# A change to a kernel

A Trainium2 kernel in raw Bass for eight cores. Each change is traced through the code before it is run; then its result is given, and at the end why.

## The inputs

From the reference program:

~~~python
D_MODEL = 1024
BATCH = 8
SEQ = 4096
DEPTH = 1
MLSTM_HEADS = 4
MLSTM_DIM = D_MODEL
MLSTM_HEAD_DIM = MLSTM_DIM // MLSTM_HEADS
MLSTM_CHUNK = 64
CONV_WIDTH = 3
SGU_DIM = D_MODEL
SGU_GROUPS = 8
SGU_GROUP_DIM = SGU_DIM // SGU_GROUPS
SGU_CHUNK = 128
FF_DIM = 4 * D_MODEL
N_BRANCH = 2
N_GATE_ROWS = 4
F_BIAS_LO = 3.0
F_BIAS_HI = 6.0
EPS = 1e-6
IN_SIZES = (2 * MLSTM_DIM, MLSTM_DIM, MLSTM_DIM, SGU_DIM, SGU_DIM, N_BRANCH * D_MODEL, N_GATE_ROWS * MLSTM_HEADS)
D_IN = 2 * MLSTM_DIM + MLSTM_DIM + MLSTM_DIM + SGU_DIM + SGU_DIM + N_BRANCH * D_MODEL + N_GATE_ROWS * MLSTM_HEADS
kernel_name = 'hybrid_mlstm_sgu_block'
def setup_inputs(seed: int = 0) -> dict:
    key = jax.random.key(seed)
    ks = jax.random.split(key, 20)
    D = D_MODEL
    H = MLSTM_HEADS
    nrm = jax.random.normal
    f32 = jnp.float32
    x = nrm(ks[0], (BATCH, SEQ, D), f32)
    c = nrm(ks[1], (BATCH, D), f32)
    w_ada = nrm(ks[2], (DEPTH, D, 6 * D), f32) * (0.5 * D ** -0.5)
    b_ada = 0.01 * nrm(ks[3], (DEPTH, 6 * D), f32)
    norm1_g = 1.0 + 0.01 * nrm(ks[4], (DEPTH, D), f32)
    norm2_g = 1.0 + 0.01 * nrm(ks[5], (DEPTH, D), f32)
    w_in = nrm(ks[6], (DEPTH, D, D_IN), f32) * D ** -0.5
    f_lin = jnp.linspace(F_BIAS_LO, F_BIAS_HI, H, dtype=f32)
    zeros_h = jnp.zeros((H,), f32)
    b_if = jnp.stack([zeros_h, f_lin, zeros_h, f_lin])[None] + 0.1 * nrm(ks[7], (DEPTH, N_GATE_ROWS, H), f32)
    conv_w = nrm(ks[8], (DEPTH, CONV_WIDTH, 2 * MLSTM_DIM), f32) * CONV_WIDTH ** -0.5
    conv_b = 0.01 * nrm(ks[9], (DEPTH, 2 * MLSTM_DIM), f32)
    mh_g = 1.0 + 0.01 * nrm(ks[10], (DEPTH, MLSTM_DIM), f32)
    ln_v_g = 1.0 + 0.01 * nrm(ks[11], (DEPTH, SGU_DIM), f32)
    ln_v_b = 0.01 * nrm(ks[12], (DEPTH, SGU_DIM), f32)
    w_s = nrm(ks[13], (DEPTH, SGU_GROUPS, SGU_CHUNK, SGU_CHUNK), f32) * SGU_CHUNK ** -0.5
    b_s = 1.0 + 0.1 * nrm(ks[14], (DEPTH, SGU_GROUPS, SGU_CHUNK), f32)
    w_out = nrm(ks[15], (DEPTH, D, D), f32) * D ** -0.5
    w1 = nrm(ks[16], (DEPTH, D, FF_DIM), f32) * D ** -0.5
    w2 = nrm(ks[17], (DEPTH, FF_DIM, D), f32) * FF_DIM ** -0.5
    normf_g = 1.0 + 0.01 * nrm(ks[18], (D,), f32)
    return {'x': x, 'c': c, 'w_ada': w_ada, 'b_ada': b_ada, 'norm1_g': norm1_g, 'norm2_g': norm2_g,
            'w_in': w_in, 'b_if': b_if, 'conv_w': conv_w, 'conv_b': conv_b, 'mh_g': mh_g,
            'ln_v_g': ln_v_g, 'ln_v_b': ln_v_b, 'w_s': w_s, 'b_s': b_s, 'w_out': w_out,
            'w1': w1, 'w2': w2, 'normf_g': normf_g}
~~~

## The kernel

This version passes the check below. Parts that the changes do not touch are left out, as marked.

~~~python
import numpy as np
import ml_dtypes
from contextlib import ExitStack
import concourse.bass as bass
import concourse.mybir as mybir
from concourse.bass_utils import run_bass_kernel_spmd
F32 = mybir.dt.float32
BF16 = mybir.dt.bfloat16
ALU = mybir.AluOpType
AF = mybir.ActivationFunctionType
D = 1024
S = 4096
NT = 32
# ... lines 14 to 18 left out
PAIRS = ((2, 3), (0, 1), (4, 5))
GROUP = {V: 2, U: 0, M: 4}
# ... lines 21 to 38 left out
SLOTS = ((0, 1, 2, 3, 4, 5, 6, 7), (8, 9, 7, 6, 5, 4, 3, 2), (1, 0, 2, 3, 4, 5, 6, 7), (9, 8, 7, 6, 5, 4, 3, 2))
NG = S // 256
# ... lines 41 to 55 left out
                at[bank] = key
    return out, at
# ... lines 58 to 67 stand in the diff
    return 4 * m - 2 + s_ + 1 if m else s_ + 1
def f1_bank(q):
    return (0, 1, 3)[q % 3] if q >= 4 else q % 2
def build_program(debug=False):
    nc = bass.Bass("TRN2", target_bir_lowering=False)
    def din(name, shape, dt=F32):
        return nc.dram_tensor(name, list(shape), dt, kind="ExternalInput").ap()
# ... lines 75 to 82 left out
    w_gt = din("w_gt", [128, 128])
# ... lines 84 to 91 left out
    wsT = din("wsT", [128, 1024])
# ... lines 93 to 101 left out
    mod_d = nc.dram_tensor("mod_d", [6 * D], F32, kind=sk).ap()
# ... lines 103 to 111 left out
    with es:
        arena = es.enter_context(nc.sbuf_tensor("arena", [128, ARENA_WORDS], F32))
        ps_all = es.enter_context(nc.psum_tensor("ps", [128, 4096], F32))[:, :]
        banks = [ps_all[:, i * 512:(i + 1) * 512] for i in range(8)]
        def sem(name):
            return es.enter_context(nc.semaphore(name))
        def view(off, shape, dt=F32):
            n = int(np.prod(shape[1:]))
            nb = (n * (4 if dt == F32 else 2) + 31) // 32 * 32
            ap = arena[:, off // 4:(off + nb) // 4]
            if dt != F32:
                ap = ap.bitcast(dt)
            ap = ap[:, 0:n]
            if len(shape) == 3:
                ap = ap.rearrange("p (a b) -> p a b", a=shape[1], b=shape[2])
            return ap
        def bank_bf(i):
            return banks[i][:, :].bitcast(BF16)
        ident = view(0, [128, 128], BF16)
        neghalf = view(256, [128, 8])
        n2gs = view(288, [128, 8])
        sm4 = view(320, [128, 256])
        A2p = view(1344, [128, 8])
# ... lines 135 to 148 left out
        wss = view(121024, [128, 8, 128], BF16)
# ... lines 150 to 153 left out
        wg = view(160448, [128, 8, 16], BF16)
# ... lines 155 to 211 left out
        mxi = [view(o, [128, D], BF16) for o in (71872, 73920)]
        h2t = view(80256, [128, D], BF16)
        xg = [[view(112256, [128, D]), view(47296, [128, D])], [view(97920, [128, D]), view(165888, [128, D])]]
        mT = view(169984, [128, 8, 256], BF16)
# ... lines 216 to 221 stand in the diff
        g2s = view(157312, [128, D])
        nfs = view(1408, [128, D])
        w1p = [[view(o, [128, 8, 512], BF16)] for o in (102016, 116352, 124544, 132736, 14528, 6336, 193536)]
# ... lines 225 to 231 stand in the diff
            return p_[kc // w][:, kc % w, (ft % 4) * 128:(ft % 4 + 1) * 128]
        def w2t(ft, hh):
# ... lines 234 to 236 left out
        cst0, cst1, cst2 = sem("const0_in"), sem("const1_in"), sem("const2to7_in")
# ... lines 238 to 244 stand in the diff
        wo_cast, w12_cast = sem("wo_cast"), sem("w12_cast")
        wqkv_in = [sem(f"wqkv{n}_in") for n in range(3)]
        wog_in = sem("wog_in")
        mhs_in = [sem(f"mhs{n}_in") for n in range(2)]
        hf_out = [sem(f"hf{n}_out") for n in range(2)]
        hfi_in = [sem(f"hfi{n}_in") for n in range(3)]
# ... lines 251 to 260 stand in the diff
        act_ld, act_sq, act_cp, act_cast = [sem("act_" + n) for n in ("ld", "sq", "cp", "cast")]
        dve_ws, dve_row, dve_nv, dve_mul, dve_add, dve_cast, dve_bn, dve_ln, dve_vn, dve_b6, dve_y = [
            sem("dve_" + n) for n in ("ws", "row", "nv", "mul", "add", "cast", "bn", "ln", "vn", "b6", "y")]
        pool_ms, pool_rs, pool_mul, pool_add, pool_rs2 = [sem("pool_" + n) for n in ("ms", "rs", "mul", "add", "rs2")]
        act_ge, act_gx, act_gu, dve_ge, dve_gu, pe_gc = [sem(n) for n in ("act_ge", "act_gx", "act_gu", "dve_ge", "dve_gu", "pe_gc")]
        pe_z, pe_hl, pe_v, pe_s, pe_nF, pe_nB, pe_dF, pe_dB, pe_og = [
            sem("pe_" + n) for n in ("z", "hl", "v", "s", "nF", "nB", "dF", "dB", "og")]
        act_zc, act_sl, act_vB, act_cF, act_cB, act_hf, act_tg, act_tgs, act_qq = [
            sem("act_" + n) for n in ("zc", "sl", "vB", "cF", "cB", "hf", "tg", "tgs", "qq")]
        dve_hl, dve_cv, dve_vF, dve_P, dve_hF, dve_hB, dve_den, dve_hs, dve_mx, dve_kt = [
            sem("dve_" + n) for n in ("hl", "cv", "vF", "P", "hF", "hB", "den", "hs", "mx", "kt")]
# ... lines 272 to 279 stand in the diff
            def _(h):
                def ada(kc):
                    wi = wia[kc]
                    h.wait_ge(wad_in[wi], 32 if kc == 7 else 16)
                    for j in range(4):
                        mm = h.matmul(banks[0][32 * j:32 * j + 1, 0:512], cact[:, kc:kc + 1], wad[wi][:, j * 512:(j + 1) * 512],
                                      start=kc == 0, stop=kc == 7)
                    mm.then_inc(pe_ada, 1)
# ... lines 288 to 297 left out
                def hT_tr(i):
# ... lines 299 to 307 left out
                    for kc in range(8):
                        mm = h.transpose(bank_bf(7)[:, kc * 128:(kc + 1) * 128], xh[i % 2][:, kc * 128:(kc + 1) * 128], ident)
                    mm.then_inc(pe_tr, 1)
                def proj(kind, i):
# ... lines 312 to 316 left out
                    for hh in range(2):
                        if n >= 3:
                            h.wait_ge(act_ev, 2 * (n - 3) + hh + 1)
                        for kc in range(8):
                            mm = h.matmul(banks[PAIRS[n % 3][hh]][:, 0:512], hTt(kc, i), wsgu4[:, GROUP[kind] + hh, kc, :],
                                          start=kc == 0, stop=kc == 7)
                        mm.then_inc(pe_pj, 1)
                def mix(i, rnd):
                    if rnd == 0:
                        h.wait_ge(dve_vn, i + 1)
                    if i == 0:
                        h.wait_ge(dve_ws, 2)
# ... lines 329 to 331 left out
                    for g8 in range(4 * rnd, 4 * rnd + 4):
                        mm = h.matmul(banks[6][:, (g8 % 4) * 128:(g8 % 4 + 1) * 128], wss[:, g8, :],
                                      vn[bufs(i)[0]][:, g8 * 128:(g8 + 1) * 128], start=True, stop=True)
# ... lines 335 to 341 stand in the diff
                    mm.then_inc(pe_b6, 1)
                def mod(n):
                    h.wait_ge(wst_in, 16 * (n + 1))
                    h.wait_ge(dve_b6, USE6["m", n])
                    for kc in range(8):
                        for j in range(4):
                            mm = h.matmul(banks[6][32 * j:32 * j + 1, 0:128], cact[:, kc:kc + 1], wst[:, kc, j * 128:(j + 1) * 128],
                                          start=kc == 0, stop=kc == 7)
                    mm.then_inc(pe_b6, 1)
                def gate_sums(j):
# ... lines 352 to 354 left out
                    if j == 0:
                        h.wait_ge(cst1, 16)
                        h.wait_ge(act_tr, NT)
# ... lines 358 to 375 left out
                def halo_ends(hd, k):
# ... lines 377 to 379 left out
                    for c_ in range(2):
                        for kc in range(8):
                            mm = h.matmul(z[:, c_ * 14:(c_ + 1) * 14].rearrange("p (b n) -> p b n", b=7),
# ... lines 383 to 386 left out
                def qk(n):
# ... lines 388 to 397 left out
                    for kc in range(8):
                        mm = h.matmul(banks[n % 2][:, 0:512], wqkv[ct // 2][:, kc, (ct % 2) * 128:(ct % 2 + 1) * 128], hT4[:, b, kc, :],
                                      start=kc == 0, stop=kc == 7)
                    mm.then_inc(pe_z, 1)
                def v(B, pr):
# ... lines 403 to 405 left out
                    for j in range(2):
                        for kc in range(8):
                            mm = h.matmul(z[:, j * 256:(j + 1) * 256], hTt(kc, 4 * (B % 8) + 2 * pr + j), wqkv[2][:, kc, :],
                                          start=kc == 0, stop=kc == 7)
                    mm.then_inc(pe_v, 1)
                def kT_tr(B):
# ... lines 412 to 414 left out
                    for c_ in range(4):
                        for j in range(2):
                            mm = h.transpose(zb[:, c_ * 256 + j * 128:c_ * 256 + (j + 1) * 128], kTb[B % 2][:, j, c_ * 128:(c_ + 1) * 128], ident)
                    mm.then_inc(pe_tr, 1)
                def s(B):
# ... lines 420 to 422 left out
                    for c_ in range(4):
                        cs = slice(c_ * 128, (c_ + 1) * 128)
                        for j in range(2):
                            mm = h.matmul(z[:, cs], kTb[B % 2][:, j, cs], q[:, j, cs], start=j == 0, stop=j == 1)
# ... lines 427 to 446 left out
                def dC_F(t):
# ... lines 448 to 461 left out
                    for j in range(2):
                        mm = h.matmul(banks[6 + j][:, 0:257], ktS[SLOTS[hF][i // 4]][:, c_, j * 128:(j + 1) * 128], vF[B % 2][:, c_, 0:257],
# ... lines 464 to 480 left out
                def dC_B(t):
# ... lines 482 to 488 left out
                    for j in range(2):
                        mm = h.matmul(banks[6 + j][:, 0:257], ktS[sl][:, c_, j * 128:(j + 1) * 128], vB[sl][:, c_, 0:257], start=True, stop=True)
                    mm.then_inc(pe_dB, 1)
                def og(t):
# ... lines 493 to 499 left out
                    wo = wog3 if tB >= 96 else wog
# ... lines 501 to 535 stand in the diff
                        h.wait_ge(dve_cv, 2 * (126 + q) + 2)
                    elif q == 5:
                        h.wait_ge(act_tg, 128)
# ... lines 539 to 545 stand in the diff
                    for kc in range(8):
                        mm = h.matmul(banks[f1_bank(q)][:, 0:256], w1t(ft, kc), h2T[(15 - n) % 2][:, kc, :], start=kc == 0, stop=kc == 7)
                    mm.then_inc(pe_f1, 1)
                def ffn2(q):
                    n, ft = q // 32, q % 32
                    h.wait_ge(dve_f, q + 1)
                    for s_ in range(2):
                        for hh in range(2):
                            if ft == 0 and n == 0:
                                h.wait_ge((act_hf, dve_hs, dve_hB, dve_hB)[2 * s_ + hh], (128, 128, 124, 124)[2 * s_ + hh])
                            elif ft == 0 and s_ == 0:
                                h.wait_ge(dve_ev2, 2 * (n - 1) + hh + 1)
                            elif ft == 0:
                                h.wait_ge(act_ev, 192 + 2 * (n - 1) + hh + 1)
                            mm = h.matmul(banks[4 + 2 * s_ + hh][:, 0:512], fT[q % 4][:, s_ * 128:(s_ + 1) * 128], w2t(ft, hh),
                                          start=ft == 0, stop=ft == 31)
                    mm.then_inc(pe_f2, 1)
                def ffn2_end(s_):
                    for ft in (29, 30, 31):
                        h.wait_ge(dve_f, 480 + ft + 1)
                        for hh in range(2):
                            mm = h.matmul(banks[4 + 2 * s_ + hh][:, 0:512], fT[ft % 4][:, s_ * 128:(s_ + 1) * 128], w2t(ft, hh),
# ... lines 568 to 656 left out
                for t in range(128):
# ... lines 658 to 679 left out
                    if B < 32:
# ... lines 681 to 686 left out
                        elif m == 2:
# ... lines 688 to 690 left out
                for t in range(128, 160):
                    k = t - 128
                    num_B(t)
# ... lines 694 to 709 stand in the diff
                    for ft in range(32):
                        q = 32 * n + ft
                        if q + 2 >= 4 and q + 2 < 32 * NG:
                            ffn1(q + 2)
                        if n < NG - 1 or ft < 29:
                            ffn2(q)
                        elif ft == 31:
# ... lines 717 to 728 stand in the diff
                    h.activation((A1b, lgs, lbs)[j][:, hh * 512:(hh + 1) * 512], banks[5 + hh][:, :], AF.Copy)._wait_ge(pe_row, 2 * j + hh + 1).then_inc(act_ld, 1)
# ... lines 730 to 734 left out
                def cp(i):
                    h.activation(xbuf(i), xbuf(i), AF.Copy, scale=ss[:, i:i + 1])._wait_ge(pool_rs, i + 1).then_inc(act_cp, 1)
                def cast(n):
# ... lines 738 to 740 left out
                    h.activation(wsgu4[:, g:g + 2, 2 * (n % 4), :], wad[wi][:, 0:1024].rearrange("p (g n) -> p g n", g=2), AF.Copy
                                 ).then_inc(act_cast, 1)
                def hT_ev(i):
# ... lines 744 to 747 left out
                    h.activation(hT4[:, i // 4, :, (i % 4) * 128:(i % 4 + 1) * 128], bank_bf(7).rearrange("p (a b) -> p a b", a=8, b=128),
# ... lines 749 to 821 left out
                def h_F(t):
# ... lines 823 to 832 left out
                    h.activation(dst, banks[4][:, 0:256], AF.Copy, scale=sml[:, so + 2:so + 3]).then_inc(act_hf, 1)
# ... lines 834 to 838 left out
                def tg_half(t):
                    h.activation(tg[t % 2], tg[t % 2], AF.Copy, scale=0.5, bias=0.5)._wait_ge(act_tg, t - 31).then_inc(act_tgs, 1)
                def sq_h(t):
                    tB, so = t - 32, (t % 8) * 8
# ... lines 843 to 862 stand in the diff
                    if q >= 3:
                        h.wait_ge(dve_f, q - 2)
                    h.activation(sq4[q % 3], banks[f1_bank(q)][:, 0:256], AF.Square)._wait_ge(pe_f1, q + 1).then_inc(act_sq4, 1)
                def out_ev(n):
                    h.wait_ge(pe_f2, 32 * n + 32)
                    h.wait_ge(pool_rx, 2 * (n + 1) + 2)
                    for hh in range(2):
                        h.activation(tf[1][:, hh * 512:(hh + 1) * 512], banks[6 + hh][:, :], AF.Copy).then_inc(act_ev, 1)
# ... lines 871 to 984 left out
                for t in range(128):
# ... lines 986 to 1005 left out
                    elif m == 1 and prep:
                        silu(4 * B + 1)
                    elif m == 2 and prep:
# ... lines 1009 to 1017 left out
                for t in range(128, 160):
# ... lines 1019 to 1021 left out
                        sq_h(t - 1)
# ... lines 1023 to 1038 stand in the diff
                    m = n + 1
                    for ft in range(32):
                        q = 32 * n + ft
                        if q + 2 >= 4 and q + 2 < 32 * NG:
                            f_sq(q + 2)
# ... lines 1044 to 1051 stand in the diff
                                h2_ev(m, (ft - 17) // 6)
                    if m < NG:
                        out_ev(n)
                for s_ in range(2):
                    so = s_ * 8
                    for hh in range(2):
# ... lines 1058 to 1060 left out
                        else:
                            h.wait_ge(dve_l, 4 + 2 * hh)
                        h.activation(tf[s_][:, cs], xg[0][s_][:, cs], AF.Square, accum_out=sm4[:, so + 3 + hh:so + 4 + hh]).then_inc(act_rms, 1)
            @block.vector
            def _(h):
                def eps_in(i):
                    h.tensor_scalar(ss[:, 32 + i:33 + i], ss[:, i:i + 1], 1.0 / D, EPS, ALU.mult, ALU.add)._wait_ge(act_sq, i + 1).then_inc(dve_nv, 1)
# ... lines 1068 to 1213 left out
                def h_B(t):
# ... lines 1215 to 1221 left out
                    h.scalar_tensor_tensor(hs[t % 2], banks[5][:, 0:256], sml[:, so + 3:so + 4], hfi[t % 3], ALU.mult, ALU.add)._wait_ge(dve_den, 3 * t + 3).then_inc(dve_hs, 1)
# ... lines 1223 to 1228 left out
                def mxi_add(m, s_):
                    h.wait_ge(mxi_in[s_], 16 * (m + 1))
                    h.tensor_tensor(mxi[s_], mxi[s_], h2t, ALU.add)._wait_ge(mixa_in, 16 * (2 * m + s_ + 1)).then_inc(dve_mxa, 1)
# ... lines 1232 to 1238 stand in the diff
                def resid_eps(m, s_):
                    so = ((2 * (15 - m) + s_) % 32) * 8
                    h.tensor_scalar(sm4[:, so + 1:so + 2], sm4[:, so:so + 1], 1.0 / D, EPS, ALU.mult, ALU.add)._wait_ge(act_rms, rms_no(m, s_, False)).then_inc(dve_rms, 1)
                def h2_norm(m, s_):
# ... lines 1243 to 1251 stand in the diff
                    if q >= 4:
                        h.wait_ge(pe_f2, q - 3)
                    h.scalar_tensor_tensor(fT[q % 4], banks[f1_bank(q)][:, 0:256], 0.0, sq4[q % 3], ALU.is_gt, ALU.mult)._wait_ge(act_sq4, q + 1).then_inc(dve_f, 1)
                def out_ev(n):
                    h.wait_ge(pe_f2, 32 * n + 32)
                    h.wait_ge(pool_rx, 2 * (n + 1) + 1)
                    if n == 0:
                        h.wait_ge(g2nf_in, 32)
                    for hh in range(2):
                        cs = slice(hh * 512, (hh + 1) * 512)
                        h.tensor_tensor(tf[0][:, cs], banks[4 + hh][:, :], g2s[:, cs], ALU.mult).then_inc(dve_ev2, 1)
                def out_eps(m, s_):
                    so = ((2 * (15 - m) + s_) % 32) * 8
                    h.tensor_scalar(sm4[:, so + 4:so + 5], sm4[:, so + 3:so + 4], 1.0 / D, EPS, ALU.mult, ALU.add)._wait_ge(act_rms, rms_no(m, s_, True)).then_inc(dve_rms, 1)
                def out_norm(m, s_):
                    so = ((2 * (15 - m) + s_) % 32) * 8
                    h.scalar_tensor_tensor(tf[s_], xg[(15 - m) % 2][s_], sm4[:, so + 5:so + 6], nfs, ALU.mult, ALU.mult)._wait_ge(pool_rms, rms_no(m, s_, True)).then_inc(dve_fin, 1)
                h.tensor_scalar(bh, bss, 0.5, None, ALU.mult)._wait_ge(cst2, 96).then_inc(dve_ws, 1)
# ... lines 1270 to 1298 left out
                bn(1, 0)
# ... lines 1300 to 1306 stand in the diff
                bn(2, 1)
# ... lines 1308 to 1437 left out
                for t in range(128, 160):
# ... lines 1439 to 1444 left out
                        mx_out(t - 2 if k else 127)
# ... lines 1446 to 1466 stand in the diff
                mx_out(159)
                for n in range(NG):
                    m = n + 1
                    for ft in range(32):
                        q = 32 * n + ft
                        if q + 2 >= 4 and q + 2 < 32 * NG:
                            f_out(q + 2)
# ... lines 1474 to 1477 left out
                        if m < NG:
                            if 10 <= ft < 14 and n > 0:
                                mo_ev(m, (ft - 10) // 2, ft % 2)
                            if ft in (14, 19):
                                resid_eps(m, (ft - 14) // 5)
                            if ft in (15, 20):
                                h2_norm(m, (ft - 15) // 5)
# ... lines 1485 to 1508 left out
            def _(h):
# ... lines 1510 to 1578 left out
                def resid(m, s_):
                    X = xg[(15 - m) % 2][s_]
                    h.wait_ge(dve_mo, 4 * m + 2 * s_ + 2)
                    h.tensor_tensor(X, tf[s_], X, ALU.add)._wait_ge(xg_in[(15 - m) % 2][s_], 16 * (m // 2 + 1)).then_inc(pool_rx, 1)
                def resid_rs(m, s_):
                    so = ((2 * (15 - m) + s_) % 32) * 8
                    h.tensor_tensor(sm4[:, so + 2:so + 3], sm4[:, so + 1:so + 2], neghalf[:, 0:1], ALU.pow)._wait_ge(dve_rms, rms_no(m, s_, False)).then_inc(pool_rms, 1)
                def out_add(m, s_):
                    X = xg[(15 - m) % 2][s_]
                    if s_ == 0:
                        h.wait_ge(dve_ev2, 2 * m + 2)
                    else:
                        if m == 0:
                            h.wait_ge(g2nf_in, 32)
                        h.tensor_tensor(tf[1], tf[1], g2s, ALU.mult)._wait_ge(act_ev, 192 + 2 * m + 2).then_inc(pool_fm, 1)
                        h.wait_ge(pool_fm, m + 1)
                    h.tensor_tensor(X, tf[s_], X, ALU.add).then_inc(pool_fx, 1)
                def out_rs(m, s_):
                    so = ((2 * (15 - m) + s_) % 32) * 8
                    h.tensor_tensor(sm4[:, so + 5:so + 6], sm4[:, so + 4:so + 5], neghalf[:, 0:1], ALU.pow)._wait_ge(dve_rms, rms_no(m, s_, True)).then_inc(pool_rms, 1)
# ... lines 1599 to 1601 left out
                for i in range(5):
# ... lines 1603 to 1610 stand in the diff
                rs2(2)
# ... lines 1612 to 1655 left out
                for t in range(160):
# ... lines 1657 to 1674 left out
                        head_cast(24 + t)
# ... lines 1676 to 1685 stand in the diff
                    m = n + 1
# ... lines 1687 to 1691 left out
                    if m < NG:
                        for s_ in range(2):
                            resid(m, s_)
                        for s_ in range(2):
                            resid_rs(m, s_)
                for hh in range(2):
                    cs = slice(hh * 512, (hh + 1) * 512)
                    h.tensor_tensor(xg[0][0][:, cs], tf[0][:, cs], xg[0][0][:, cs], ALU.add)._wait_ge(dve_l, hh + 1).then_inc(pool_fx, 1)
                for s_ in range(2):
                    so = s_ * 8
                    h.tensor_tensor(sm4[:, so + 5:so + 6], sm4[:, so + 6:so + 7], neghalf[:, 0:1], ALU.pow)._wait_ge(dve_rms, 64 + 2 * s_).then_inc(pool_rms, 1)
            @block.sync
            def _(h):
# ... lines 1705 to 1783 left out
                    h.dma_start(out=mixa_d[iB * 128:(iB + 1) * 128, hB * 256:(hB + 1) * 256], in_=mxo[t % 2]).then_inc(mixa_out[t % 2], 16)
# ... lines 1785 to 1791 stand in the diff
                    tB = 96 + 31 - i
# ... lines 1793 to 1801 stand in the diff
                        h.wait_ge(dve_fin, 2 * (m - 2) + s_ + 1)
# ... lines 1803 to 1811 left out
                def out_store(m, s_):
                    i = 2 * (15 - m) + s_
                    h.wait_ge(dve_fin, 2 * m + s_ + 1)
# ... lines 1815 to 1879 left out
                for t in range(160):
# ... lines 1881 to 1890 left out
                    if 0 < hd < 4:
                        if (t + 7) % 32 < 2:
                            wqkv_ld(hd, 1 - (t + 7) % 32)
                        elif (t + 7) % 32 == 3:
# ... lines 1895 to 1899 left out
                    if k == 0:
# ... lines 1901 to 1904 left out
                        mxi_ld(0, 0)
                        mxi_ld(0, 1)
                        h.wait_ge(wo_cast, 64)
# ... lines 1908 to 1914 stand in the diff
                        for n in range(2):
                            h.wait_ge(hf_out[n], 960)
                        mixa_ld(0, 0)
                    if k == 4:
                        h.wait_ge(pe_og, 100)
# ... lines 1920 to 1934 stand in the diff
                        w1_ld(1)
# ... lines 1936 to 1939 left out
                    if k == 20:
# ... lines 1941 to 1956 stand in the diff
                h.wait_ge(pe_og, 128)
# ... lines 1958 to 1969 left out
                h.dma_start(out=g2s, in_=mod_d[5120:6144].partition_broadcast(128)).then_inc(g2nf_in, 16)
                h.dma_start(out=nfs, in_=nfgb).then_inc(g2nf_in, 16)
                for n in range(NG):
                    m = n + 1
                    for s_ in range(2):
                        if n > 0:
                            out_store(n - 1, s_)
                            if m < NG:
# ... lines 1978 to 1986 stand in the diff
                        h.dma_start(out=out[s_ * 128:(s_ + 1) * 128, hh * 512:(hh + 1) * 512], in_=tf[s_][:, hh * 512:(hh + 1) * 512]
# ... lines 1988 to 2039 left out
~~~

## The check

Each version is built for the chip and then run in the instruction-level simulator with its race detector on. The run must end, and the outputs must be finite and agree with the reference within bounds. A version can fail by a data race, a semaphore race, a deadlock, NaN or inf, wrong values, a read of memory that it has not written, or a refusal by the build. The simulator fills memory that was never written with NaN and refuses most reads of bytes that still belong to an earlier tile. The race detector takes semaphore waits and drains, with what follows from them, as order. Queue order serves between TensorE's matmuls and transposes, except in the row-tile case below; on another engine it does not order a compute instruction's write after an earlier compute instruction's read, whatever the distance. It also counts as data races, when nothing orders them, two engines on one PSUM bank and 32-partition quadrant, reads included; two matmuls from different row tiles of one tiling mode into one bank and quadrant; and two Pool instructions in which different Q7 cores both read or both write the same 16 partitions, the cores being counted from each operand's start partition. A wait on an engine's compute instruction covers its earlier compute instructions. Most reads of SBUF or PSUM bytes last written under another tensor's name are refused, padding included.

## Change 1, to the kernel above

~~~diff
--- before.py
+++ after.py
@@ -58,10 +58,8 @@
 BVUSE, BVEND = bv_order()
 def kT_no(B):
     return NT + B + 1
-def mT_no(m, s_):
-    return 64 + 4 * m + s_ + 1
 def h2_no(m, s_):
-    return 64 + 4 * m + 2 + s_ + 1
+    return NT + 2 * m + s_ + 1
 def rms_no(m, s_, final):
     if final:
         return 4 * (m + 1) + s_ + 1
@@ -216,6 +214,7 @@
         wos = [view(o, [128, 8, 512], BF16) for o in (174080, 89728)]
         g1s = view(201728, [128, D])
         tf = [view(205824, [128, D]), view(63680, [128, D])]
+        h2x = view(161408, [128, 8, 128], BF16)
         h2T = [view(51392, [128, 8, 256], BF16), view(67776, [128, 8, 256], BF16)]
         sq4 = [view(182272 + 1024 * k, [128, 256]) for k in range(3)]
         fT = [view(110208 + 512 * k, [128, 256], BF16) for k in range(4)]
@@ -225,7 +224,7 @@
         w1p += [[view(o, [128, 2, 512], BF16) for o in (187392, 189440, 191488, 209920)]]
         w2p = [[view(o, [128, 4, 1024], BF16)] for o in (55488, 39104, 30912, 22720, 140928, 149120)]
         w2p += [[view(o, [128, 1, 1024], BF16) for o in (75968, 78016, 82304, 84352)],
-                [view(o, [128, 1, 1024], BF16) for o in (86400, 161408, 163456, 185344)]]
+                [view(o, [128, 1, 1024], BF16) for o in (86400, 199680, 163456, 185344)]]
         def w1t(ft, kc):
             p_ = w1p[ft // 4]
             w = 8 // len(p_)
@@ -238,7 +237,7 @@
         wad_in = [sem(f"wad{n}_in") for n in range(8)]
         nrow_in, bada_in = sem("nrow_in"), sem("bada_in")
         x_in = [sem(f"x{n}_in") for n in range(5)]
-        wss_in, wg_in, wst_in = sem("wss_in"), sem("wg_in"), sem("wst_in")
+        wsg_in, wst_in = sem("wsg_in"), sem("wst_in")
         mod_out = sem("mod_out")
         mix_out_s = [sem(f"mix{n}_out") for n in range(5)]
         head_cast_s = [sem(f"head_cast{n}") for n in range(5)]
@@ -251,10 +250,12 @@
         mixa_out = [sem(f"mixa{n}_out") for n in range(2)]
         mxi_in = [sem(f"mxi{n}_in") for n in range(2)]
         mixa_in = sem("mixa_in")
+        mT_in = [sem(f"mT{n}_in") for n in range(2)]
+        h2x_in = sem("h2x_in")
         xg_in = [[sem(f"xg{k}{s_}_in") for s_ in range(2)] for k in range(2)]
         wos_in = sem("wos_in")
         w12_in = [sem(f"w12{n}_in") for n in range(8)]
-        g1_in, ab2_in, g2nf_in = sem("g1_in"), sem("ab2_in"), sem("g2nf_in")
+        ab2_in, g2nf_in = sem("ab2_in"), sem("g2nf_in")
         out_st = [sem(f"out{n}_st") for n in range(2)]
         pe_tr, act_tr, act_ev = sem("pe_tr"), sem("act_tr"), sem("act_ev")
         pe_ada, pe_row, pe_pj, pe_b6 = [sem("pe_" + n) for n in ("ada", "row", "pj", "b6")]
@@ -272,8 +273,8 @@
         pool_uc, pool_cv, pool_cB, pool_tgs, pool_ya, pool_y2, pool_qr = [sem("pool_" + n) for n in ("uc", "cv", "cB", "tgs", "ya", "y2", "qr")]
         pe_mo, pe_f1, pe_f2, pe_fl = [sem("pe_" + n) for n in ("mo", "f1", "f2", "fl")]
         act_rms, act_sq4 = sem("act_rms"), sem("act_sq4")
-        dve_a2, dve_mxa, dve_mo, dve_rms, dve_h2t, dve_h2, dve_f, dve_ev2, dve_fin, dve_l = [
-            sem("dve_" + n) for n in ("a2", "mxa", "mo", "rms", "h2t", "h2", "f", "ev2", "fin", "l")]
+        dve_mxa, dve_mo, dve_rms, dve_h2t, dve_h2, dve_f, dve_ev2, dve_fin, dve_l = [
+            sem("dve_" + n) for n in ("mxa", "mo", "rms", "h2t", "h2", "f", "ev2", "fin", "l")]
         pool_rx, pool_rms, pool_fm, pool_fx = [sem("pool_" + n) for n in ("rx", "rms", "fm", "fx")]
         with nc.Block() as block:
             @block.tensor
@@ -335,7 +336,7 @@
                     mm.then_inc(pe_b6, 1)
                 def gates(i):
                     if i == 0:
-                        h.wait_ge(wg_in, 16)
+                        h.wait_ge(wsg_in, 32)
                     h.wait_ge(dve_b6, USE6["g", i])
                     for kc in range(8):
                         mm = h.matmul(banks[6][:, 0:16], hTt(kc, i), wg[:, kc, :], start=kc == 0, stop=kc == 7)
@@ -501,35 +502,17 @@
                     for kc in range(8):
                         mm = h.matmul(banks[3][:, 0:512], hTt(kc, iB), wo[:, kc, :], start=kc == 0, stop=kc == 7)
                     mm.then_inc(pe_og, 1)
-                def mix_tr(m, s_):
-                    h.wait_ge(dve_mxa, 2 * m + s_ + 1)
-                    if m == 0 and s_ == 0:
-                        h.wait_ge(act_vB, 64)
-                    elif s_ == 1:
-                        h.wait_ge(act_tr, mT_no(m, 0) - 32)
-                    else:
-                        h.wait_ge(dve_h2, 2 * m)
-                    for kc in range(8):
-                        mm = h.transpose(bank_bf(2)[:, kc * 128:(kc + 1) * 128], mxi[s_][:, kc * 128:(kc + 1) * 128], ident)
-                    mm.then_inc(pe_tr, 1)
                 def mix_o(m, s_, hh):
                     if m == 0 and s_ == 0 and hh == 0:
-                        h.wait_ge(wos_in, 32)
-                    h.wait_ge(act_tr, mT_no(m, 1) - 32)
-                    if s_ or hh:
+                        h.wait_ge(wos_in, 48)
+                    h.wait_ge(mT_in[s_], 16 * (m + 1))
+                    if m or s_ or hh:
                         h.wait_ge(dve_mo, 4 * m + 2 * s_ + hh)
+                    else:
+                        h.wait_ge(act_vB, 64)
                     for kc in range(8):
                         mm = h.matmul(banks[2][:, 0:512], mT[:, kc, s_ * 128:(s_ + 1) * 128], wos[hh][:, kc, :], start=kc == 0, stop=kc == 7)
                     mm.then_inc(pe_mo, 1)
-                def h2_tr(m, s_):
-                    h.wait_ge(dve_h2t, 2 * m + s_ + 1)
-                    if s_ == 0:
-                        h.wait_ge(dve_mo, 4 * m + 4)
-                    else:
-                        h.wait_ge(dve_h2, 2 * m + 1)
-                    for kc in range(8):
-                        mm = h.transpose(bank_bf(2)[:, kc * 128:(kc + 1) * 128], h2t[:, kc * 128:(kc + 1) * 128], ident)
-                    mm.then_inc(pe_tr, 1)
                 def ffn1(q):
                     n, ft = q // 32, q % 32
                     if q < 2:
@@ -539,7 +522,7 @@
                     else:
                         h.wait_ge(dve_f, {2: 1, 3: 2, 4: 4, 6: 3, 7: 5}.get(q, q - 2))
                     if ft == 0:
-                        h.wait_ge(act_tr, h2_no(n, 1) - 32)
+                        h.wait_ge(act_tr, h2_no(n, 1))
                         h.wait_ge(dve_h2, 2 * n + 2)
                     if n == 0 and ft % 4 == 0:
                         h.wait_ge(w12_in[ft // 4], 16 * (len(w1p[ft // 4]) + len(w2p[ft // 4])))
@@ -694,16 +677,10 @@
                     if k < 31:
                         dC_B(t)
                     og(t)
-                    if k in (7, 10):
-                        mix_tr(0, (k - 7) // 3)
-                    if 11 <= k < 15:
-                        mix_o(0, (k - 11) // 2, (k - 11) % 2)
-                    if k in (17, 21):
-                        h2_tr(0, (k - 17) // 4)
-                    if 23 <= k < 27:
-                        ffn1(k - 23)
-                    if k in (24, 27):
-                        mix_tr(1, (k - 24) // 3)
+                    if 12 <= k < 16:
+                        mix_o(0, (k - 12) // 2, k % 2)
+                    if 24 <= k < 28:
+                        ffn1(k - 24)
                     if k >= 28:
                         mix_o(1, (k - 28) // 2, (k - 28) % 2)
                 for n in range(NG):
@@ -717,12 +694,8 @@
                             ffn2_end(0)
                             ffn2_end(1)
                         if n < NG - 1:
-                            if ft in (6, 8) and n > 0:
-                                mix_tr(n + 1, (ft - 6) // 2)
                             if 10 <= ft < 14 and n > 0:
                                 mix_o(n + 1, (ft - 10) // 2, ft % 2)
-                            if ft in (17, 23):
-                                h2_tr(n + 1, (ft - 17) // 6)
             @block.scalar
             def _(h):
                 def vec(j, hh):
@@ -843,20 +816,18 @@
                     if tB >= 2:
                         h.wait_ge(act_qq, tB - 1)
                     h.activation(sqj[t % 2], hs[t % 2], AF.Square, accum_out=sml[:, so + 4:so + 5])._wait_ge(dve_hs, tB + 1).then_inc(act_qq, 1)
-                def mT_ev(m, s_):
-                    h.activation(mT[:, :, s_ * 128:(s_ + 1) * 128], bank_bf(2).rearrange("p (a b) -> p a b", a=8, b=128), AF.Copy)._wait_ge(pe_tr, mT_no(m, s_)).then_inc(act_tr, 1)
                 def resid_sq(m, s_):
                     so = ((2 * (15 - m) + s_) % 32) * 8
                     if s_ == 1:
-                        h.wait_ge(pe_tr, h2_no(m, 0))
+                        h.wait_ge(h2x_in, 32 * m + 16)
                     h.activation(h2t, xg[(15 - m) % 2][s_], AF.Square, accum_out=sm4[:, so:so + 1])._wait_ge(pool_rx, 2 * m + s_ + 1).then_inc(act_rms, 1)
                 def h2_ev(m, s_):
-                    h.wait_ge(pe_tr, h2_no(m, s_))
+                    h.wait_ge(h2x_in, 32 * m + 16 * (s_ + 1))
                     if m == 0 and s_ == 0:
-                        h.wait_ge(dve_a2, 1)
+                        h.wait_ge(dve_ws, 3)
                         h.wait_ge(ab2_in, 32)
                     for kc in range(4):
-                        a = h.activation(h2T[(15 - m) % 2][:, kc, s_ * 128:(s_ + 1) * 128], bank_bf(2)[:, kc * 128:(kc + 1) * 128], AF.Identity,
+                        a = h.activation(h2T[(15 - m) % 2][:, kc, s_ * 128:(s_ + 1) * 128], h2x[:, kc, :], AF.Identity,
                                          scale=A2p[:, kc:kc + 1], bias=B2p[:, kc:kc + 1])
                     a.then_inc(act_tr, 1)
                 def f_sq(q):
@@ -1023,16 +994,12 @@
                     if k < 31:
                         C_B(t)
                     tanh(t)
-                    if k in (7, 10):
-                        mT_ev(0, (k - 7) // 3)
-                    if k in (14, 18):
-                        resid_sq(0, (k - 14) // 4)
-                    if k in (17, 21):
-                        h2_ev(0, (k - 17) // 4)
-                    if 23 <= k < 27:
-                        f_sq(k - 23)
-                    if k in (24, 27):
-                        mT_ev(1, (k - 24) // 3)
+                    if k in (15, 19):
+                        resid_sq(0, (k - 15) // 4)
+                    if k in (19, 23):
+                        h2_ev(0, (k - 19) // 4)
+                    if 24 <= k < 28:
+                        f_sq(k - 24)
                 tg_half(159)
                 sq_h(159)
                 for n in range(NG):
@@ -1044,8 +1011,6 @@
                         if n > 0 and ft in (3, 6):
                             out_sq(n - 1, (ft - 3) // 3)
                         if m < NG:
-                            if ft in (6, 8) and n > 0:
-                                mT_ev(m, (ft - 6) // 2)
                             if ft in (13, 18):
                                 resid_sq(m, (ft - 13) // 5)
                             if ft in (17, 23):
@@ -1232,7 +1197,7 @@
                 def mo_ev(m, s_, hh):
                     cs = slice(hh * 512, (hh + 1) * 512)
                     if m == 0 and s_ == 0 and hh == 0:
-                        h.wait_ge(g1_in, 16)
+                        h.wait_ge(wos_in, 48)
                     if m >= 2 and hh == 0:
                         h.wait_ge(out_st[s_], 16 * (m - 1))
                     h.tensor_tensor(tf[s_][:, cs], banks[2][:, :], g1s[:, cs], ALU.mult)._wait_ge(pe_mo, 4 * m + 2 * s_ + hh + 1).then_inc(dve_mo, 1)
@@ -1243,9 +1208,11 @@
                     so = ((2 * (15 - m) + s_) % 32) * 8
                     h.tensor_scalar(h2t, xg[(15 - m) % 2][s_], sm4[:, so + 2:so + 3], None, ALU.mult)._wait_ge(pool_rms, rms_no(m, s_, False)).then_inc(dve_h2t, 1)
                 def h2_ev(m, s_):
-                    h.wait_ge(act_tr, h2_no(m, s_) - 32)
+                    h.wait_ge(h2x_in, 32 * m + 16 * (s_ + 1))
+                    if m == 0 and s_ == 0:
+                        h.wait_ge(ab2_in, 32)
                     for kc in range(4, 8):
-                        a = h.tensor_scalar(h2T[(15 - m) % 2][:, kc, s_ * 128:(s_ + 1) * 128], bank_bf(2)[:, kc * 128:(kc + 1) * 128],
+                        a = h.tensor_scalar(h2T[(15 - m) % 2][:, kc, s_ * 128:(s_ + 1) * 128], h2x[:, kc, :],
                                             A2p[:, kc:kc + 1], B2p[:, kc:kc + 1], ALU.mult, ALU.add)
                     a.then_inc(dve_h2, 1)
                 def f_out(q):
@@ -1300,7 +1267,7 @@
                 ln_out(0)
                 bn(1, 1)
                 cast(5)
-                h.tensor_scalar(wss, wss, 0.5, None, ALU.mult)._wait_ge(wss_in, 16).then_inc(dve_ws, 1)
+                h.tensor_scalar(wss, wss, 0.5, None, ALU.mult)._wait_ge(wsg_in, 32).then_inc(dve_ws, 1)
                 ln_stats(1)
                 bn(2, 0)
                 ln_out(1)
@@ -1446,21 +1413,21 @@
                     den_inv(t)
                     h_B(t)
                     if k == 0:
-                        h.scalar_tensor_tensor(A2p, A2p, 1.0, n2gs, ALU.add, ALU.mult)._wait_ge(ab2_in, 32).then_inc(dve_a2, 1)
+                        h.scalar_tensor_tensor(A2p, A2p, 1.0, n2gs, ALU.add, ALU.mult)._wait_ge(ab2_in, 32).then_inc(dve_ws, 1)
                     if k in (6, 9):
                         mxi_add(0, (k - 6) // 3)
-                    if 11 <= k < 15:
-                        mo_ev(0, (k - 11) // 2, (k - 11) % 2)
-                    if k in (15, 19):
-                        resid_eps(0, (k - 15) // 4)
+                    if 12 <= k < 16:
+                        mo_ev(0, (k - 12) // 2, k % 2)
                     if k in (16, 20):
-                        h2_norm(0, (k - 16) // 4)
-                    if k in (18, 22):
-                        h2_ev(0, (k - 18) // 4)
-                    if k in (23, 26):
-                        mxi_add(1, (k - 23) // 3)
-                    if 23 <= k < 27:
-                        f_out(k - 23)
+                        resid_eps(0, (k - 16) // 4)
+                    if k in (17, 21):
+                        h2_norm(0, (k - 17) // 4)
+                    if k in (19, 23):
+                        h2_ev(0, (k - 19) // 4)
+                    if k in (24, 27):
+                        mxi_add(1, (k - 24) // 3)
+                    if 24 <= k < 28:
+                        f_out(k - 24)
                     if k >= 28:
                         mo_ev(1, (k - 28) // 2, (k - 28) % 2)
                 mx_out(158)
@@ -1603,8 +1570,8 @@
                     rs(i)
                 for i in range(2, 5):
                     add_b(i)
-                h.dma_start(out=wss, in_=wsT.rearrange("p (g q) -> p g q", g=8)).then_inc(wss_in, 16)
-                h.dma_start(out=wg.rearrange("p a b -> p (a b)"), in_=w_gt).then_inc(wg_in, 16)
+                h.dma_start(out=wss, in_=wsT.rearrange("p (g q) -> p g q", g=8)).then_inc(wsg_in, 16)
+                h.dma_start(out=wg.rearrange("p a b -> p (a b)"), in_=w_gt).then_inc(wsg_in, 16)
                 rs2(0)
                 rs2(1)
                 rs(5)
@@ -1676,10 +1643,10 @@
                     elif t < 128 and t % 2 == 0:
                         h.wait_ge(dve_den, 3 * t + 3)
                         ffn_cast((t - 56) // 2)
-                    if t - 128 in (13, 15):
-                        resid(0, (t - 141) // 2)
-                    if t - 128 in (15, 19):
-                        resid_rs(0, (t - 143) // 4)
+                    if t - 128 in (14, 16):
+                        resid(0, (t - 142) // 2)
+                    if t - 128 in (16, 20):
+                        resid_rs(0, (t - 144) // 4)
                 y2_out(159)
                 rms_h(159)
                 for n in range(NG):
@@ -1785,7 +1752,7 @@
                 def mxi_ld(m, s_):
                     i = 2 * (15 - m) + s_
                     if m:
-                        h.wait_ge(pe_tr, mT_no(m - 1, s_))
+                        h.wait_ge(mT_in[s_], 16 * m)
                     h.dma_start(out=mxi[s_], in_=mix_d[i * 128:(i + 1) * 128, :]).then_inc(mxi_in[s_], 16)
                 def mixa_ld(m, s_):
                     i = 2 * (15 - m) + s_
@@ -1793,9 +1760,20 @@
                     if s_ == 1:
                         h.wait_ge(dve_mxa, 2 * m + 1)
                     elif m:
-                        h.wait_ge(pe_tr, h2_no(m - 1, 1))
+                        h.wait_ge(h2x_in, 32 * m)
                     h.wait_ge(mixa_out[tB % 2], 16 * (tB // 2 + 1))
                     h.dma_start(out=h2t, in_=mixa_d[i * 128:(i + 1) * 128, :]).then_inc(mixa_in, 16)
+                def mix_tr(m, s_):
+                    h.wait_ge(dve_mxa, 2 * m + s_ + 1)
+                    if m:
+                        h.wait_ge(pe_mo, 4 * m - 2 + 2 * s_)
+                    h.dma_start_transpose(out=mT[:, :, s_ * 128:(s_ + 1) * 128], in_=mxi[s_]).then_inc(mT_in[s_], 16)
+                def h2_tr(m, s_):
+                    h.wait_ge(dve_h2t, 2 * m + s_ + 1)
+                    if m or s_:
+                        h.wait_ge(act_tr, h2_no(m, s_) - 1)
+                        h.wait_ge(dve_h2, 2 * m + s_)
+                    h.dma_start_transpose(out=h2x, in_=h2t).then_inc(h2x_in, 16)
                 def xg_ld(m, s_):
                     i, kg = 2 * (15 - m) + s_, (15 - m) % 2
                     if m >= 2:
@@ -1908,7 +1886,7 @@
                         h.wait_ge(pe_og, 96)
                         for j in range(2):
                             h.dma_start(out=wos[j], in_=wo_d[j]).then_inc(wos_in, 16)
-                        h.dma_start(out=g1s, in_=mod_d[2048:3072].partition_broadcast(128)).then_inc(g1_in, 16)
+                        h.dma_start(out=g1s, in_=mod_d[2048:3072].partition_broadcast(128)).then_inc(wos_in, 16)
                         xg_ld(0, 0)
                         xg_ld(0, 1)
                     if k == 5:
@@ -1920,15 +1898,20 @@
                         h.wait_ge(w12_cast, 512)
                         w1_ld(0)
                     if k == 7:
+                        mix_tr(0, 0)
                         mixa_ld(0, 1)
-                    if k == 8:
+                    if k == 9:
                         mxi_ld(1, 0)
+                    if k == 10:
+                        mix_tr(0, 1)
                     if k == 8:
                         h.wait_ge(pe_og, 104)
                         w2_ld(0)
                         xg_ld(1, 0)
-                    if k == 11:
+                    if k == 12:
                         mxi_ld(1, 1)
+                    if k in (18, 22):
+                        h2_tr(0, (k - 18) // 4)
                     if k == 12:
                         h.wait_ge(pe_og, 108)
                         xg_ld(1, 1)
@@ -1941,16 +1924,21 @@
                         h.wait_ge(pe_og, 116)
                         w2_ld(2)
                         w1_ld(3)
-                    if k == 22:
+                    if k == 23:
                         mixa_ld(1, 0)
+                    if k == 25:
+                        mix_tr(1, 0)
+                        mixa_ld(1, 1)
+                    if k == 28:
+                        mix_tr(1, 1)
                     if k == 24:
-                        mixa_ld(1, 1)
                         h.wait_ge(pe_og, 120)
                         w2_ld(3)
-                    if k == 25:
+                    if k == 27:
                         mxi_ld(2, 0)
+                    if k == 30:
+                        mxi_ld(2, 1)
                     if k == 28:
-                        mxi_ld(2, 1)
                         h.wait_ge(pe_og, 124)
                         w1_ld(4)
                         w2_ld(4)
@@ -1978,9 +1966,14 @@
                                 xg_ld(m, s_)
                             if m + 1 < NG:
                                 mxi_ld(m + 1, s_)
+                    if m < NG:
+                        h2_tr(m, 0)
+                        h2_tr(m, 1)
                     if m + 1 < NG:
                         mixa_ld(m + 1, 0)
+                        mix_tr(m + 1, 0)
                         mixa_ld(m + 1, 1)
+                        mix_tr(m + 1, 1)
                 for s_ in range(2):
                     for hh in range(2):
                         h.wait_ge(dve_fin, 31 + 2 * s_ + hh)
~~~

### Trace

1. Hunks in order:
 - `mT_no` is removed and `h2_no` becomes `NT + 2m + s_ + 1`.
 - A new `h2x` is placed at 161408, `[128, 8, 128]` BF16.
 - In `w2p[7]`, the second piece moves from 161408 to 199680.
 - `wss_in` and `wg_in` merge into `wsg_in`. `g1_in` merges into `wos_in` (wait 48). `dve_a2` merges into `dve_ws`.
 - `mT_in` (two) and `h2x_in` are added.
 - PE loses `mix_tr` and `h2_tr`. `mix_o` and `ffn1` get new waits.
 - ACT loses `mT_ev`. `resid_sq` and `h2_ev` use `h2x_in`, and `h2_ev` reads `h2x` instead of bank 2.
 - DVE `h2_ev` does the same. `mo_ev` and the `A2p` update change semaphores.
 - The k slots move by one or two on PE, ACT, DVE and Pool.
 - Sync gains `mix_tr` and `h2_tr` as DMA transposes, with new slots for `mxi_ld` and `mixa_ld`.

2. Merged semaphores. `wsg_in` gets 16 + 16 and both waits ask for 32. `wos_in` gets 16 (wos 0) + 16 (wos 1) + 16 (g1s), and both waits ask for 48. No wait uses an intermediate value, so the order in which the DMAs complete cannot matter. `dve_ws` counts bh 1, wss 2, A2p 3; the mix waits for 2 and ACT's `h2_ev` for 3. These close.

3. `act_tr` count. The old waits used `h2_no - 32`, so kT transposes count on `pe_tr` only and the ACT base is NT = 32. With `mT_ev` gone, `h2_ev(0,0)` gives 33, `(0,1)` 34 and `(15,1)` 64. `h2_tr(0,1)` waits `act_tr` >= 33 and `dve_h2` >= 1, so both halves of the first `h2x` have been read. `h2_tr(1,0)` waits 34 and 2. `ffn1` at n = 15 waits 64 and 32. Consistent.

4. `h2x_in` with one semaphore for both s_. Could two DMAs be in flight on it? `h2_tr(m,1)` is issued only after `h2_ev(m,0)`, which itself waited `32m + 16`. The next increment therefore starts after the previous 16 are complete. `mT_in` is separate per s_, and `mix_tr(m, s_)` waits `pe_mo` at `4m - 2 + 2*s_`. For m = 1 that is 2 and 4, the two matmul groups that read each half of `mT`, each behind `mT_in`. No mixed increments.

5. Does sync deadlock? At k = 7, `mix_tr(0,0)` needs `dve_mxa` 1, from DVE k = 6. At k = 10, `mix_tr(0,1)` needs 2, from k = 9. At k = 18, `h2_tr(0,0)` needs `dve_h2t` 1, from k = 17. At k = 22, `h2_tr(0,1)` needs 2 (k = 21) and the k = 19 evacuations. At k = 25, `mix_tr(1,0)` needs `dve_mxa` 3 (k = 24), which needs `mixa_ld(1,0)` from k = 23. At k = 28, `mix_tr(1,1)` needs `mxi_ld(1,1)` from k = 12 and `mixa_ld(1,1)` from k = 25, and DVE adds at k = 27. In the tail at n = 0, `h2_tr(1,0)` follows `h2_norm` at ft = 15, and `mix_tr(2,0)` follows an add whose lines are left out. No cycle shows in the printed lines.

6. `h2t` reuse. `mixa_ld(m,0)` waits `h2x_in` >= 32m, both transposes of the previous m finished. `resid_sq(m,1)` overwrites `h2t` as scratch only after `h2x_in` >= 32m + 16, the first transpose finished. The removed `pe_tr` waits are replaced one for one.

7. Transposes against the Trainium skill's DMA page: 2-byte dtype, SBUF destination, an HWDGE issuer, a partition dim of 128, offsets 161408 = 32 * 5044 and 169984 = 32 * 5312. All the printed transposes come from SP, one stream, so the two-stream corruption does not arise among them. How the builder takes the three-dimensional `out` does not show in the code.

8. Bank 2. Its only late users are now `mix_o` on PE and `mo_ev` on DVE. `mix_o(0,0,0)` waits `act_vB` 64, and each later one waits `dve_mo` at its own index, with `mo_ev` behind `pe_mo`. For m = 1 the first wait is `dve_mo` 4, the four evacuations of m = 0. Ordered.

9. New addresses. `h2x`: 8 * 128 * 2 = 2048 bytes, 161408 to 163456. `g2s` covers 157312 to 161408 and the next `w2p` piece starts at 163456, so it fits between the printed late tiles. Who held 161408 before k = 18 stands in left-out lines.

10. Is 199680 free? The piece is `[128, 1, 1024]` BF16, 2048 bytes, 199680 to 201728, just under `g1s` at 201728. The last offset of the first `w1p` list is 193536, index 6, built by `view(o, [128, 8, 512], BF16)`: 8 * 512 * 2 = 8192 bytes, 193536 to 201728. So 199680 lies inside `w1p[6]`. Each kc takes 1024 bytes, and the piece covers kc = 6 and kc = 7 (193536 + 6144 = 199680).

11. Could the two tiles live at different times? `w1t(ft, kc)` reads `w1p[ft // 4]`, so ft 24 to 27 read `w1p[6]` in every group n = 0 to 15. `w2p[7]` serves ft 28 to 31 in `ffn2`, also in every group. `ffn1` waits for `w12_in[ft // 4]` only when n == 0, so each weight is loaded once and both tiles must be resident to the end. The overlap is a real conflict.

12. What orders the accesses? The loads count on `w12_in[6]` and `w12_in[7]`. `ffn1` at q = 24 waits only on `w12_in[6]`, and `w12_in[7]` is first asked for at q = 28. No printed wait puts the `w2p[7]` load after the `w1p[6]` load, or clear of the PE reads at q = 24 to 27. The Trainium skill's DMA page says that two DMAs through the same engine or queue are not ordered in their writes; only a completion semaphore orders them. The exact load slots are left out, but no diff line adds a wait for this new sharing. The two DMA writes, or the load and the matmul reads, touch the same bytes unordered.

13. If some hidden wait did order them, the second load would destroy the first tile's two kc slices (or `w2`'s row 29), and all later groups would multiply by wrong weights. There is no schedule on which both tiles survive.

14. Ranking: the semaphore rework and the transposes hold up in the printed lines. The moved `w2p` piece inside `w1p[6]` is certain to go wrong. With the race detector on, it should be met as an unordered write to SBUF at 199680 to 201728 before outputs are compared, so a data race is forecast, with wrong values as the alternative.

Verdict before the run: it fails with a data race (chance of passing: 4 in 100).

### Result

The version failed with a data race.

~~~text
RaceCondition: Single-core race (core 0)
WRITE(arena) without proper synchronization with prior op WRITE(arena) that updates w126_in to 16, but this WRITE only waited on w126_in >= 0. Both are SDMA packets (numbered per (queue, engine) ring, over the whole run, in the order their producers registered them): prior is packets on HWDGE queue of SP (qSPDynamicHW) engines 0,1,2,3,4,5,6,7,8,9,10,11,12,13,14,15 (#596 on engine 0); current is packets on HWDGE queue of SP (qSPDynamicHW) engines 0,1,2,3,4,5,6,7,8,9,10,11,12,13,14,15 (#602 on engine 0): same ring (engine 0), but no packet from #596 up to (not including) #602 carries DMB or WB,  [cut]
Prior Instruction I-29319 :  SP DMACopy out=[dt.bfloat16@arena_set+96768:[[105984, 128], [1, 4096]]] in=[dt.bfloat16@w1_d_set+3145728:[[4096, 128], [1, 4096]]] queue=qSPDynamicHW mode=Copy oob_is_err=True cce_op=AluOpType.bypass single_packet=False ant_dge_precooked=True  update:S[w126_in]+=16
Current Instruction I-29326 :  SP DMACopy out=[dt.bfloat16@arena_set+99840:[[105984, 128], [1, 1024]]] in=[dt.bfloat16@w2_d_set+3671040:[[4096, 128], [1, 1024]]] queue=qSPDynamicHW mode=Copy oob_is_err=True cce_op=AluOpType.bypass single_packet=False ant_dge_precooked=True  update:S[w127_in]+=16
~~~

## Trying a fix

Steps 10 to 12 found this. The prior write's 96768 and the current write's 99840 are two-byte offsets, 193536 and 199680: `w1p[6]` and the moved `w2p[7]` piece. The piece needs its old 161408 back, while `h2x` can borrow `mT`'s idle first half. The message is cut.

~~~diff
--- before.py
+++ after.py
@@ -215,5 +215,5 @@
         g1s = view(201728, [128, D])
         tf = [view(205824, [128, D]), view(63680, [128, D])]
-        h2x = view(161408, [128, 8, 128], BF16)
+        h2x = mT[:, :, 0:128]
         h2T = [view(51392, [128, 8, 256], BF16), view(67776, [128, 8, 256], BF16)]
         sq4 = [view(182272 + 1024 * k, [128, 256]) for k in range(3)]
@@ -225,5 +225,5 @@
         w2p = [[view(o, [128, 4, 1024], BF16)] for o in (55488, 39104, 30912, 22720, 140928, 149120)]
         w2p += [[view(o, [128, 1, 1024], BF16) for o in (75968, 78016, 82304, 84352)],
-                [view(o, [128, 1, 1024], BF16) for o in (86400, 199680, 163456, 185344)]]
+                [view(o, [128, 1, 1024], BF16) for o in (86400, 161408, 163456, 185344)]]
         def w1t(ft, kc):
             p_ = w1p[ft // 4]
@@ -1768,4 +1768,6 @@
                     if m:
                         h.wait_ge(pe_mo, 4 * m - 2 + 2 * s_)
+                        h.wait_ge(act_tr, h2_no(m - 1, 1))
+                        h.wait_ge(dve_h2, 2 * m)
                     h.dma_start_transpose(out=mT[:, :, s_ * 128:(s_ + 1) * 128], in_=mxi[s_]).then_inc(mT_in[s_], 16)
                 def h2_tr(m, s_):
~~~

The weight pieces no longer overlap. `h2_tr(m, 0)` already follows `mix_o(m, 0, 1)` through `dve_mo`, `pool_rx` and `dve_h2t`, and `mix_tr(m + 1, 0)` now waits for both readers of the last `h2x`. The new risks are a cycle if a left-out `mxi_add` stands before `h2_ev`, which is unlikely, and a second fault in the transposes or moved slots that the first race hid. Chance of passing: 66 in 100.

The patched version passed the check.

The run confirms that the overlap is gone, and the race with it; the patched version was not run on a chip. The patch cures the fault. It gives up a separate `h2x`, and an overlap: the next `mix_tr` waits until `h2_ev` has read `mT`'s first half. No run tested the two new waits alone; they could stand under `s_ == 0`, since SP issues that transpose first. The forecast's word on `mxi_add` guessed at left-out lines.

## Why change 1 failed

The rule that decides is on the Trainium skill's DMA page: one queue does not order the writes of two DMAs; a completion semaphore does. Before the change no wait was needed, because the piece at 161408 shared no byte with `w1p[6]`.

A chip would be harmed too, by the code's arithmetic: `ffn1` at ft 24 to 27 and `ffn2` at ft 29 (`ffn2_end` in the last group) read these shared bytes in all 16 groups, and each weight is awaited only at n == 0, so one tile is always damaged. A wait between the loads would only turn the race into wrong values (not run).

The trace in hindsight. Step 10 decided it, with steps 11 and 12 adding the shared lifetime and the missing wait. The message confirms the first of step 12's two candidate pairs, load against load.

Two wordings are false. Step 11 says that `w2p[7]` serves ft 28 to 31 in `ffn2` in every group; at n = 15, ft 29 to 31 go through `ffn2_end`, which reads the same tiles, so the shared lifetime holds. Step 12 says `ffn1` at q = 24 "waits only on `w12_in[6]`"; it also waits `dve_f` at q - 2 = 22. That wait does not order the two loads against each other, so the finding stands.

Step 12 left the load slots open; the message shows the `w1p[6]` load before the `w2p[7]` load on SP. Step 5 named left-out lines; the patched version keeps those slots, adds waits and still ends, so no deadlock lay there. Step 9's question about 161408 before k = 18 no longer arises for `h2x` in the patched version, which moves it into `mT`. Step 7's doubt over the three-dimensional `out` is settled for the build and the simulator: the patched version transposes into slices of `mT` and its outputs agree.

To carry over. When a new buffer in a hand-laid arena evicts an old tile to another offset, compute start and end in bytes of every tile around the new offset, the ones that begin far below it included. Then check whether any overlapping tile is live at the same time. Where none is, a wait or an explicit drain, or what follows from them, must still order the last access to the earlier tile before the first write of the later one (a DMA's read ahead of a later DMA's write on the same queue is left aside here).
